# Final RMS norm: sum of squares taken from the transposed token rows on ScalarE instead of through TensorE

A Trainium2 kernel in raw Bass, reviewed for correctness before it was run.

## The reference

~~~python
import math
import jax
import jax.numpy as jnp
from jax import lax
import numpy as np
D_MODEL = 1024
BATCH = 1
SEQ = 256
DEPTH = 2
DEC_BATCH = 8
DEC_SEQ = 4
PAST_LEN = 2048
PAGE_SIZE = 128
N_MIXERS = 2
N_MLSTM_LAYERS = (DEPTH + 1) // 2
N_CMLP_LAYERS = DEPTH // 2
MLSTM_PROJ = 2
MLSTM_INNER = MLSTM_PROJ * D_MODEL
MLSTM_HEADS = 4
MLSTM_HEAD_DIM = MLSTM_INNER // MLSTM_HEADS
QKV_BLOCK = 4
N_QKV_BLOCKS = MLSTM_INNER // QKV_BLOCK
CONV_WIDTH = 4
MLSTM_CHUNK = 64
STAB_INIT = -1e30
CMLP_CHUNK = 128
CMLP_HIDDEN = 4 * D_MODEL
CMLP_HALF = CMLP_HIDDEN // 2
CMLP_GROUPS = 8
CMLP_GROUP_DIM = CMLP_HALF // CMLP_GROUPS
MOE_GROUPS = 4
MOE_EXPERTS_PER_GROUP = 8
MOE_TOP_GROUPS = 1
MOE_TOP_K = 2
MOE_HIDDEN = 512
kernel_name = 'mlstm_gmlp_hier_moe_decoder_step'
def rms_norm(x, g, eps=1e-6):
    xf = x.astype(jnp.float32)
    y = xf * lax.rsqrt(jnp.mean(xf * xf, axis=-1, keepdims=True) + eps)
    return (y * g.astype(jnp.float32)).astype(x.dtype)
def layer_norm(x, w, b, eps=1e-5):
    xf = x.astype(jnp.float32)
    mu = jnp.mean(xf, axis=-1, keepdims=True)
    var = jnp.mean(jnp.square(xf - mu), axis=-1, keepdims=True)
    y = (xf - mu) * lax.rsqrt(var + eps) * w.astype(jnp.float32) + b.astype(jnp.float32)
    return y.astype(x.dtype)
def head_layer_norm(h, w, eps=1e-5):
    mu = jnp.mean(h, axis=-1, keepdims=True)
    var = jnp.mean(jnp.square(h - mu), axis=-1, keepdims=True)
    return (h - mu) * lax.rsqrt(var + eps) * w.astype(jnp.float32)
def causal_depthwise_conv(x_ext, w, b, out_len):
    y = x_ext[:, 0:out_len] * w[0]
    for j in range(1, CONV_WIDTH):
        y = y + x_ext[:, j:j + out_len] * w[j]
    return y + b
def headwise_proj(t, w):
    bsz, s, _ = t.shape
    y = jnp.einsum('bsnc,ncd->bsnd', t.reshape(bsz, s, N_QKV_BLOCKS, QKV_BLOCK), w)
    return y.reshape(bsz, s, MLSTM_INNER)
def mlstm_chunk_step(carry, inp):
    c_prev, n_prev, m_prev = carry
    q, k, v, ig, lf = inp
    length = q.shape[2]
    bcum = jnp.cumsum(lf, axis=-1)
    causal = jnp.tril(jnp.ones((length, length), dtype=bool))
    log_d = jnp.where(causal, bcum[..., :, None] - bcum[..., None, :] + ig[..., None, :], -jnp.inf)
    m_inter = bcum + m_prev[..., None]
    m_t = jnp.maximum(m_inter, jnp.max(log_d, axis=-1))
    s = jnp.einsum('bhld,bhsd->bhls', q, k) * jnp.exp(log_d - m_t[..., None])
    inter = jnp.exp(m_inter - m_t)
    num = jnp.einsum('bhls,bhsv->bhlv', s, v) + inter[..., None] * jnp.einsum('bhld,bhdv->bhlv', q, c_prev)
    den = jnp.sum(s, axis=-1) + inter * jnp.einsum('bhld,bhd->bhl', q, n_prev)
    h = num / jnp.maximum(jnp.abs(den), jnp.exp(-m_t))[..., None]
    m_new = m_t[..., -1]
    w = jnp.exp(bcum[..., -1:] - bcum + ig - m_new[..., None])
    decay = jnp.exp(bcum[..., -1] + m_prev - m_new)
    wk = w[..., None] * k
    c_new = decay[..., None, None] * c_prev + jnp.einsum('bhld,bhlv->bhdv', wk, v)
    n_new = decay[..., None] * n_prev + jnp.sum(wk, axis=2)
    return (c_new, n_new, m_new), h
def mlstm_cell(q, k, v, ig, lf, c0, n0, m0):
    bsz, s = q.shape[0], q.shape[1]
    length = math.gcd(s, MLSTM_CHUNK)
    nc = s // length
    def to_chunks(t):
        t = t.reshape((bsz, nc, length) + t.shape[2:])
        return jnp.swapaxes(jnp.moveaxis(t, 1, 0), 2, 3)
    carry0 = (c0.astype(jnp.float32), n0.astype(jnp.float32), m0.astype(jnp.float32))
    xs = (to_chunks(q), to_chunks(k), to_chunks(v), to_chunks(ig), to_chunks(lf))
    (c1, n1, m1), hs = lax.scan(mlstm_chunk_step, carry0, xs)
    h = jnp.transpose(hs, (1, 0, 3, 2, 4)).reshape(bsz, s, MLSTM_HEADS, MLSTM_HEAD_DIM)
    return h, c1, n1, m1
def mlstm_mixer(x, conv_buf, c0, n0, m0, p, j):
    bsz, s, _ = x.shape
    xm, z = jnp.split(x @ p['mlstm_w_up'][j], 2, axis=-1)
    x_ext = jnp.concatenate([conv_buf.astype(xm.dtype), xm], axis=1)
    xc = jax.nn.silu(causal_depthwise_conv(x_ext, p['mlstm_conv_w'][j], p['mlstm_conv_b'][j], s))
    q = headwise_proj(xc, p['mlstm_w_q'][j])
    k = headwise_proj(xc, p['mlstm_w_k'][j])
    v = headwise_proj(xm, p['mlstm_w_v'][j])
    qkv = jnp.concatenate([q, k, v], axis=-1)
    ig = (qkv @ p['mlstm_w_ig'][j] + p['mlstm_b_ig'][j]).astype(jnp.float32)
    lf = jax.nn.log_sigmoid((qkv @ p['mlstm_w_fg'][j] + p['mlstm_b_fg'][j]).astype(jnp.float32))
    def heads(t):
        return t.astype(jnp.float32).reshape(bsz, s, MLSTM_HEADS, MLSTM_HEAD_DIM)
    h, c1, n1, m1 = mlstm_cell(heads(q), heads(k) * (MLSTM_HEAD_DIM ** -0.5), heads(v), ig, lf, c0, n0, m0)
    h = head_layer_norm(h, p['mlstm_hn_w'][j]).reshape(bsz, s, MLSTM_INNER).astype(x.dtype)
    h = (h + p['mlstm_skip'][j] * xc) * jax.nn.silu(z)
    new_conv = x_ext[:, x_ext.shape[1] - (CONV_WIDTH - 1):]
    return h @ p['mlstm_w_down'][j], new_conv, c1, n1, m1
def chunk_mlp_mixer(x, p, j):
    bsz, s, _ = x.shape
    zz = jax.nn.gelu(x @ p['cmlp_w_in'][j] + p['cmlp_b_in'][j])
    u, v = jnp.split(zz, 2, axis=-1)
    v = layer_norm(v, p['cmlp_ln_w'][j], p['cmlp_ln_b'][j])
    pad = (-s) % CMLP_CHUNK
    nc = (s + pad) // CMLP_CHUNK
    vp = jnp.pad(v, ((0, 0), (0, pad), (0, 0))).reshape(bsz, nc, CMLP_CHUNK, CMLP_GROUPS, CMLP_GROUP_DIM)
    causal = jnp.tril(jnp.ones((CMLP_CHUNK, CMLP_CHUNK), dtype=bool))
    ws = jnp.where(causal, p['cmlp_w_s'][j], jnp.zeros_like(p['cmlp_w_s'][j]))
    bias = jnp.swapaxes(p['cmlp_b_s'][j], 0, 1)[None, None, :, :, None]
    mixed = jnp.einsum('gts,bcsgd->bctgd', ws, vp) + bias
    mixed = mixed.reshape(bsz, nc * CMLP_CHUNK, CMLP_HALF)[:, :s]
    return (u * mixed) @ p['cmlp_w_out'][j] + p['cmlp_b_out'][j], v
def hier_moe(x, p, i):
    g_prob = jax.nn.softmax((x @ p['moe_w_rg'][i] + p['moe_b_rg'][i]).astype(jnp.float32), axis=-1)
    g_w, g_idx = lax.top_k(g_prob, MOE_TOP_GROUPS)
    g_onehot = jax.nn.one_hot(g_idx[:, 0], MOE_GROUPS, dtype=jnp.float32)
    e_logits = (jnp.einsum('td,gde->tge', x, p['moe_w_re'][i]) + p['moe_b_re'][i]).astype(jnp.float32)
    e_sel = jnp.einsum('tg,tge->te', g_onehot, e_logits)
    e_top, e_idx = lax.top_k(e_sel, MOE_TOP_K)
    e_w = jax.nn.softmax(e_top, axis=-1) * g_w
    within = jnp.sum(jax.nn.one_hot(e_idx, MOE_EXPERTS_PER_GROUP, dtype=jnp.float32) * e_w[..., None], axis=1)
    combine = (g_onehot[:, :, None] * within[:, None, :]).astype(x.dtype)
    y = jnp.zeros_like(x)
    for g in range(MOE_GROUPS):
        a = jnp.einsum('td,edf->tef', x, p['moe_w_gate'][i, g])
        b = jnp.einsum('td,edf->tef', x, p['moe_w_up'][i, g])
        hg = jax.nn.silu(a) * b * combine[:, g, :, None]
        y = y + jnp.einsum('tef,efd->td', hg, p['moe_w_down'][i, g])
    return y
def run_trunk(x, conv_buf, c0, n0, m0, p):
    new_c, new_n, new_m, new_conv, new_v = [], [], [], [], []
    ja = 0
    jb = 0
    for i in range(DEPTH):
        h = rms_norm(x, p['norm_mix'][i])
        if i % N_MIXERS == 0:
            out, cb, c1, n1, m1 = mlstm_mixer(h, conv_buf[ja], c0[ja], n0[ja], m0[ja], p, ja)
            new_c.append(c1)
            new_n.append(n1)
            new_m.append(m1)
            new_conv.append(cb)
            ja += 1
        else:
            out, v = chunk_mlp_mixer(h, p, jb)
            new_v.append(v)
            jb += 1
        x = x + out
        h = rms_norm(x, p['norm_ffn'][i])
        x = x + hier_moe(h.reshape(-1, D_MODEL), p, i).reshape(x.shape)
    y = rms_norm(x, p['norm_final'])
    return y, jnp.stack(new_c), jnp.stack(new_n), jnp.stack(new_m), jnp.stack(new_conv), jnp.stack(new_v)
def setup_inputs(seed: int = 0) -> dict:
    key = jax.random.key(seed)
    ks = iter(jax.random.split(key, 48))
    def nrm(shape, scale):
        return scale * jax.random.normal(next(ks), shape, jnp.float32)
    NA, NC = N_MLSTM_LAYERS, N_CMLP_LAYERS
    H, DH, E = MLSTM_HEADS, MLSTM_HEAD_DIM, MLSTM_INNER
    NG, EPG, F = MOE_GROUPS, MOE_EXPERTS_PER_GROUP, MOE_HIDDEN
    inp = {}
    inp['x_prompt'] = nrm((BATCH, SEQ, D_MODEL), 1.0)
    inp['x_sample'] = nrm((DEC_BATCH, DEC_SEQ, D_MODEL), 1.0)
    inp['state_mlstm_C'] = nrm((NA, DEC_BATCH, H, DH, DH), 0.1)
    inp['state_mlstm_n'] = nrm((NA, DEC_BATCH, H, DH), 0.1)
    inp['state_mlstm_m'] = nrm((NA, DEC_BATCH, H), 0.5)
    inp['state_mlstm_conv'] = nrm((NA, DEC_BATCH, CONV_WIDTH - 1, E), 1.0)
    inp['norm_mix'] = 1.0 + nrm((DEPTH, D_MODEL), 0.01)
    inp['norm_ffn'] = 1.0 + nrm((DEPTH, D_MODEL), 0.01)
    inp['norm_final'] = 1.0 + nrm((D_MODEL,), 0.01)
    inp['mlstm_w_up'] = nrm((NA, D_MODEL, 2 * E), D_MODEL ** -0.5)
    inp['mlstm_conv_w'] = nrm((NA, CONV_WIDTH, E), CONV_WIDTH ** -0.5)
    inp['mlstm_conv_b'] = nrm((NA, E), 0.01)
    inp['mlstm_w_q'] = nrm((NA, N_QKV_BLOCKS, QKV_BLOCK, QKV_BLOCK), QKV_BLOCK ** -0.5)
    inp['mlstm_w_k'] = nrm((NA, N_QKV_BLOCKS, QKV_BLOCK, QKV_BLOCK), QKV_BLOCK ** -0.5)
    inp['mlstm_w_v'] = nrm((NA, N_QKV_BLOCKS, QKV_BLOCK, QKV_BLOCK), QKV_BLOCK ** -0.5)
    inp['mlstm_w_ig'] = nrm((NA, 3 * E, H), (3 * E) ** -0.5)
    inp['mlstm_b_ig'] = nrm((NA, H), 0.1)
    inp['mlstm_w_fg'] = nrm((NA, 3 * E, H), (3 * E) ** -0.5)
    inp['mlstm_b_fg'] = jnp.linspace(3.0, 6.0, H, dtype=jnp.float32)[None, :] + nrm((NA, H), 0.01)
    inp['mlstm_skip'] = 1.0 + nrm((NA, E), 0.01)
    inp['mlstm_hn_w'] = 1.0 + nrm((NA, H, DH), 0.01)
    inp['mlstm_w_down'] = nrm((NA, E, D_MODEL), E ** -0.5)
    inp['cmlp_w_in'] = nrm((NC, D_MODEL, CMLP_HIDDEN), D_MODEL ** -0.5)
    inp['cmlp_b_in'] = nrm((NC, CMLP_HIDDEN), 0.01)
    inp['cmlp_ln_w'] = 1.0 + nrm((NC, CMLP_HALF), 0.01)
    inp['cmlp_ln_b'] = nrm((NC, CMLP_HALF), 0.01)
    inp['cmlp_w_s'] = nrm((NC, CMLP_GROUPS, CMLP_CHUNK, CMLP_CHUNK), CMLP_CHUNK ** -0.5)
    inp['cmlp_b_s'] = 1.0 + nrm((NC, CMLP_GROUPS, CMLP_CHUNK), 0.1)
    inp['cmlp_w_out'] = nrm((NC, CMLP_HALF, D_MODEL), CMLP_HALF ** -0.5)
    inp['cmlp_b_out'] = nrm((NC, D_MODEL), 0.01)
    inp['moe_w_rg'] = nrm((DEPTH, D_MODEL, NG), D_MODEL ** -0.5)
    inp['moe_b_rg'] = nrm((DEPTH, NG), 0.01)
    inp['moe_w_re'] = nrm((DEPTH, NG, D_MODEL, EPG), D_MODEL ** -0.5)
    inp['moe_b_re'] = nrm((DEPTH, NG, EPG), 0.01)
    inp['moe_w_gate'] = nrm((DEPTH, NG, EPG, D_MODEL, F), D_MODEL ** -0.5)
    inp['moe_w_up'] = nrm((DEPTH, NG, EPG, D_MODEL, F), D_MODEL ** -0.5)
    inp['moe_w_down'] = nrm((DEPTH, NG, EPG, F, D_MODEL), F ** -0.5)
    return inp
def reference(x_prompt, x_sample, state_mlstm_C, state_mlstm_n, state_mlstm_m, state_mlstm_conv,
              norm_mix, norm_ffn, norm_final,
              mlstm_w_up, mlstm_conv_w, mlstm_conv_b, mlstm_w_q, mlstm_w_k, mlstm_w_v,
              mlstm_w_ig, mlstm_b_ig, mlstm_w_fg, mlstm_b_fg, mlstm_skip, mlstm_hn_w, mlstm_w_down,
              cmlp_w_in, cmlp_b_in, cmlp_ln_w, cmlp_ln_b, cmlp_w_s, cmlp_b_s, cmlp_w_out, cmlp_b_out,
              moe_w_rg, moe_b_rg, moe_w_re, moe_b_re, moe_w_gate, moe_w_up, moe_w_down):
    p = {
        'norm_mix': norm_mix, 'norm_ffn': norm_ffn, 'norm_final': norm_final,
        'mlstm_w_up': mlstm_w_up, 'mlstm_conv_w': mlstm_conv_w, 'mlstm_conv_b': mlstm_conv_b,
        'mlstm_w_q': mlstm_w_q, 'mlstm_w_k': mlstm_w_k, 'mlstm_w_v': mlstm_w_v,
        'mlstm_w_ig': mlstm_w_ig, 'mlstm_b_ig': mlstm_b_ig, 'mlstm_w_fg': mlstm_w_fg, 'mlstm_b_fg': mlstm_b_fg,
        'mlstm_skip': mlstm_skip, 'mlstm_hn_w': mlstm_hn_w, 'mlstm_w_down': mlstm_w_down,
        'cmlp_w_in': cmlp_w_in, 'cmlp_b_in': cmlp_b_in, 'cmlp_ln_w': cmlp_ln_w, 'cmlp_ln_b': cmlp_ln_b,
        'cmlp_w_s': cmlp_w_s, 'cmlp_b_s': cmlp_b_s, 'cmlp_w_out': cmlp_w_out, 'cmlp_b_out': cmlp_b_out,
        'moe_w_rg': moe_w_rg, 'moe_b_rg': moe_b_rg, 'moe_w_re': moe_w_re, 'moe_b_re': moe_b_re,
        'moe_w_gate': moe_w_gate, 'moe_w_up': moe_w_up, 'moe_w_down': moe_w_down,
    }
    bp = x_prompt.shape[0]
    conv0 = jnp.zeros((N_MLSTM_LAYERS, bp, CONV_WIDTH - 1, MLSTM_INNER), x_prompt.dtype)
    c0 = jnp.zeros((N_MLSTM_LAYERS, bp, MLSTM_HEADS, MLSTM_HEAD_DIM, MLSTM_HEAD_DIM), jnp.float32)
    n0 = jnp.zeros((N_MLSTM_LAYERS, bp, MLSTM_HEADS, MLSTM_HEAD_DIM), jnp.float32)
    m0 = jnp.full((N_MLSTM_LAYERS, bp, MLSTM_HEADS), STAB_INIT, jnp.float32)
    y_prompt, c_p, n_p, m_p, conv_p, _v_p = run_trunk(x_prompt, conv0, c0, n0, m0, p)
    y_sample, c_s, n_s, m_s, conv_s, v_s = run_trunk(x_sample, state_mlstm_conv, state_mlstm_C,
                                                     state_mlstm_n, state_mlstm_m, p)
    return (y_prompt, y_sample, c_p, n_p, m_p, conv_p, c_s, n_s, m_s, conv_s, v_s)
_drawn_inputs = setup_inputs
def setup_inputs(seed=0):
    import zlib
    import numpy as np
    out = dict(_drawn_inputs(seed))
    spreads = {}
    factors = {'norm_final': 200.0,
     'mlstm_skip': 13.224,
     'cmlp_b_in': 4.905,
     'cmlp_ln_w': 92.288,
     'cmlp_ln_b': 103.658,
     'cmlp_b_out': 37.951,
     'norm_ffn': 3.085,
     'mlstm_conv_b': 2.74,
     'mlstm_hn_w': 6.447,
     'moe_b_rg': 6.121,
     'moe_b_re': 3.138,
     'cmlp_b_s': 3.954}
    for name, (base, spread) in spreads.items():
        noise = np.random.default_rng([zlib.crc32(name.encode()), seed]).standard_normal(out[name].shape)
        drawn = base * np.exp(spread * noise) if base else spread * noise
        out[name] = jnp.asarray(drawn.astype(out[name].dtype))
    for name, factor in factors.items():
        out[name] = (out[name] * factor).astype(out[name].dtype)
    return out
~~~

## The kernel before

This version passed the check below.

Parts that the change does not touch are left out, as marked.

~~~python
from contextlib import ExitStack
import concourse.bass as bass
from concourse import mybir
F32 = mybir.dt.float32
BF16 = mybir.dt.bfloat16
I32 = mybir.dt.int32
ALU = mybir.AluOpType
ACT = mybir.ActivationFunctionType
AX = mybir.AxisListType
P = 128
D = 1024
KD = D // P
NPROMPT = 256
NB = 8
SB = 4
NS = NB * SB
NT = NPROMPT + NS
TOK = [(0, 128), (128, 128), (256, NS)]
INNER = 2048
KI = INNER // P
H = 4
DH = INNER // H
MH = DH // P
XE = 3 + NPROMPT + NB * 7
XS = 3 + NPROMPT
KSCALE = DH ** -0.5
G = 4
EPG = 8
NE = G * EPG
F = 512
MF = F // P
CAP = 32
ROUNDS = NT // CAP
QUAD = 4 * CAP
QUADS = NE // 4
TURNS = QUADS // 2
SCATTER = (3, 6, 7)
TOKROW = (3, 4, 5, 3)
SLOT = (2, 3, 0, 1, 8, 9, 6, 7, 4, 5)
PAGES = 24
PAGE_SLOT = [SLOT[n if n < 10 else n - 10 if n < 20 else n - 16] for n in range(PAGES)]
PAGE_USES = [[n for n in range(PAGES) if PAGE_SLOT[n] == slot] for slot in range(10)]
WORK = 9000
HIGH = WORK + 10 * 4096
FINAL = ((0, 1), (2, 4), (5, 3))
CG = 8
PAGE = 4096
RING = 6
NEG = -1.0e30
ZLAG = 9
UPD = [(5, 6, 1, 2)[n % 4] for n in range(28)] + [5, 6, 5, 6]
UPD_BEFORE = [max([m for m in range(n) if UPD[m] == UPD[n]], default=None) for n in range(32)]
SPREAD = (1, 2, 3, 0)
EARLIER = 1024.0
def build(nc, A, O):
    with ExitStack() as ctx:
        def sb(name, shape, dt=F32):
            return ctx.enter_context(nc.sbuf_tensor(name, shape, dt))
        sems = {}
        def s(name):
            if name not in sems:
                sems[name] = ctx.enter_context(nc.semaphore("s_" + name))
# ... lines 63 to 66 left out
                n *= d
            v = t[:, off:off + n]
            if len(dims) == 1:
                return v
            if len(dims) == 2:
                return v.rearrange("p (a b) -> p a b", b=dims[1])
            return v.rearrange("p (a b c) -> p a b c", b=dims[1], c=dims[2])
        B = [ctx.enter_context(nc.psum_tensor(f"bank{i}", [P, 512], F32)) for i in range(8)]
        xT = sb("xT", [P, KD, NT])
        hT = sb("hT", [P, KD, NT])
        ident = sb("ident", [P, P])
        ones = sb("ones", [P, P])
        beforeb = sb("beforeb", [P, P], BF16)
        onesb = sb("onesb", [P, P], BF16)
        gpk = sb("gpk", [P, 2, KD])
        bmask = sb("bmask", [P, 32])
        vecs = sb("vecs", [P, 192])
        wr = sb("wr", [P, 2, KD, 36])
        rbias = sb("rbias", [P, 2, 36])
        rows = sb("rows", [P, NT])
        small = sb("small", [P, 64])
        eps6, eps5 = small[:, 0:1], small[:, 1:2]
        rden = small[:, 2:5]
        dden = small[:, 5:8]
        slotw = small[:, 8:20]
        mvsd = small[:, 20:32]
        gfold = small[:, 50:58]
        xss, xstd, xrstd = small[:, 20:23], small[:, 23:26], small[:, 26:29]
        placew = small[:, 38:50]
        lnst = small[:, 32:38]
        table = sb("table", [1, 8], I32)
        arena = sb("arena", [P, HIGH + 2 * NT])
        ring0 = WORK + 2 * PAGE
        ring = arena[:, ring0:ring0 + RING * PAGE].rearrange("p (s f) -> p s f", f=PAGE)
        pool10 = arena[:, WORK:HIGH].rearrange("p (s f) -> p s f", f=PAGE)
        after = ring0 + RING * PAGE
        scratch = arena[:, HIGH:HIGH + 2 * NT]
        stdv, rstd = scratch[:, 0:NT], scratch[:, NT:2 * NT]
        xms = at(scratch, 0, KI, NS)
        wif = at(arena, 14256, 48, 8)
        nT = at(arena, 14640, MH, 32)
        catA = arena[0:4, 14768:14768 + NT + 8 + NS]
        tm = at(arena, 15096, 3, 12)
        decb = at(arena, 15132, H, NB)
        ibc = at(arena, 15164, H, NS)
        decn = arena[0:NB, 15292:15292 + H]
        m0 = arena[0:4, 15296:15296 + NB]
        gb = arena[0:4, 15304:15306]
        nst = arena[0:1, 15306:15306 + DH]
        nrow = arena[0:NB, after + 4608:after + 4608 + 2 * DH].rearrange("p (i d) -> p i d", i=2)
        gfinal = arena[:, ring0:ring0 + D]
        xe = at(arena, 4608, KI, XE)
        xc = at(arena, 0, KI, NT)
        qT = at(arena, 9648, KI, NT)
        kT = at(arena, after, KI, NT)
# ... lines 122 to 160 left out
        posq = rows[:, 172:178]
        rs = rows[:, 178:181]
        xtk = at(arena, 0, 2, D)
        sel = at(arena, 2048, 2, 3, QUAD)
        tokrow = at(arena, 2816, 4, NT)
        wpair = at(arena, 3968, 2, 2, NT)
        lgT = at(arena, 5120, NT)
        ysb = at(arena, 5408, 2, F)
        sg = at(arena, 6432, 2, F)
        xts = arena[0:NS, 6432:6432 + D]
        hxT = at(arena, 7456, 2, MF * 64)
        rt = at(arena, 7968, 980)
        wpart = at(rt, 0, 2, NT)
        Mb = rt[:, 0:48].bitcast(BF16).rearrange("p (j e) -> p j e", j=3)
        xq = [hT[:].rearrange("p k t -> p (k t)")[:, KD * QUAD * i:KD * QUAD * (i + 1)]
              .rearrange("p (k c) -> p k c", k=KD) for i in range(2)]
        uT = at(arena, 0, KI, NT)
        vT = at(arena, 4608, KI, NT)
        lnwb = at(arena, 4608, 2, INNER)
        vtk = at(arena, 9216, 3, INNER)
        raw_ws = at(arena, 9216, CG, P)
        wsT = at(arena, 15360, CG, P)
        beside = HIGH - PAGE
        bsb = at(arena, beside, CG, P)
        wsS = at(arena, beside + 1024, CG, NS)
        rep = at(arena, beside + 1280, 32)
        mixt = at(arena, beside + 1312, NT)
        bnst = at(arena, beside + 1600, 3, 4 * 6)
        mvc = at(arena, beside + 1672, 3, 2)
        scaled = at(arena, beside + 1680, 2, NT)
        sqx = at(arena, 0, KD, NT)
        xsq = at(arena, 0, 3, D)
        ytok = at(arena, 0, 3, D)
        V = {}
        vec_rows = [("norm_mix", 16), ("norm_ffn", 16), ("norm_final", 8), ("mlstm_conv_w", 64), ("mlstm_conv_b", 16),
                    ("cmlp_b_out", 8), ("mlstm_skip", 16), ("mlstm_hn_w", 16), ("cmlp_b_in", 32)]
        c = 0
        for name, n in vec_rows:
            V[name] = c
            c += n
        def vec(name, k):
            return vecs[:, V[name] + k:V[name] + k + 1]
        NORM = [V["norm_mix"], V["norm_ffn"], V["norm_mix"] + 8, V["norm_ffn"] + 8, V["norm_final"]]
        place = {}
        count = [0] * RING
        for key, slots in (("up", [0, 1, 2, 0]), ("z", [2, 0, 1, 3]),
                           ("down", [4, 5, 2, 3]), ("in", [0, 1, 2, 3, 4, 5, 0, 1]), ("out", [2, 3, 4, 5])):
            for j, slot in enumerate(slots):
                count[slot] += 1
                place[key, j] = (slot, 16 * count[slot])
        def page(key, j):
            return ring[:, place[key, j][0], :]
        def landed(eng, key, j):
            slot, n = place[key, j]
            eng.wait_ge(s(f"page_landed{slot}"), n)
        def expert_page(n):
            slot = PAGE_SLOT[n]
            return slot, pool10[:, slot, :].rearrange("p (k f) -> p k f", k=MF if n % 6 >= 4 else KD)
        def state(t, q):
            return t[0, q % NB, q // NB].rearrange("(i p) v -> p i v", p=P)
        def cview(q):
# ... lines 222 to 229 left out
        def _(sp):
# ... lines 231 to 241 left out
            def load_state(q):
                sp.dma_start(cview(q), state(A["state_mlstm_C"], q)).then_inc(s(f"c_landed{q % 6}"), 16)
            for j, (t0, n) in enumerate(TOK):
                src = A["x_prompt"][0, t0:t0 + n, :] if j < 2 else A["x_sample"].rearrange("b s n -> (b s) n")
                sp.dma_start(xtok[0:n, j, :], src).then_inc(s("x_landed" if j else "x_landed0"), 16)
            def load_rows(name, n):
# ... lines 248 to 323 left out
            for j in range(8):
# ... lines 325 to 330 left out
                if j == 3:
                    sp.wait_ge(s("moe_add"), last * (2 * KD) + 2 * KD)
                    sp.dma_start(raw_ws, A["cmlp_w_s"][0].rearrange("g t s -> t g s")).then_inc(s("ws_landed"), 16)
                    sp.dma_start(bsb.rearrange("p g t -> p (g t)"),
# ... lines 335 to 432 left out
        def _(act):
# ... lines 434 to 446 left out
            def norm(n):
                act.wait_ge(s("ss"), n // 2)
                act.activation(stdv, B[7][:, 0:NT], ACT.Sqrt, bias=eps6, scale=1.0 / D).then_inc(s("std"), 1)
            act.wait_ge(s("consts"), 7)
            act.activation(small[0:1, 60:61], small[0:1, 61:62], ACT.Sqrt)
            for j, (_, n) in enumerate(TOK):
                act.wait_ge(s("x_landed" if j else "x_landed0"), 32 if j else 16)
                act.activation(xsq[0:n, j, :], xtok[0:n, j, :], ACT.Square, accum_out=xss[0:n, j:j + 1]).then_inc(s("xss"), 1)
            act.wait_ge(s("xss"), 3)
            act.activation(xstd, xss, ACT.Sqrt, bias=eps6, scale=1.0 / D).then_inc(s("std"), 1)
            for i in range(2):
                get(rbias[:, i, 0:G], A["moe_b_rg"][i:i + 1].to_broadcast([P, G]))
# ... lines 459 to 486 left out
            act.wait_ge(s("gates_pe"), 1)
            act.activation(gt[0:4, 1, :], B[0][0:4, 0:NT], ACT.Identity, bias=gb[:, 0:1]).then_inc(s("gates_act"), 1)
            act.activation(gt[0:4, 2, :], B[1][0:4, 0:NT], ACT.Identity, bias=gb[:, 1:2]).then_inc(s("gates_act"), 1)
            act.wait_ge(s("gates_dve"), 1)
            act.activation(gt[0:4, 4, :], gt[0:4, 3, :], ACT.Exp, scale=-1.0).then_inc(s("gates_act"), 1)
            act.wait_ge(s("gates_act"), 4)
            act.wait_ge(s("consts"), 3)
            act.activation(gt[0:4, 3, :], gt[0:4, 4, :], ACT.Ln, bias=ones[0:4, 0:1]).then_inc(s("gates_act"), 1)
            act.wait_ge(s("gates_pe"), 2)
            for j, (_, n) in enumerate(TOK):
                b = B[2][0:n, 128 * j:128 * j + 128]
                act.activation(tm[0:n, j, 0:4], b[:, 0:4], ACT.Copy).then_inc(s("tm"), 1)
                act.activation(tm[0:n, j, 4:8], b[:, 32:36], ACT.Exp, scale=-1.0).then_inc(s("tm"), 1)
                act.activation(tm[0:n, j, 8:12], b[:, 96:100], ACT.Exp).then_inc(s("tm"), 1)
            act.activation(decn[:], B[3][0:NB, 0:H], ACT.Exp).then_inc(s("tm"), 1)
            act.wait_ge(s("tm"), 10)
            for h in range(H):
# ... lines 504 to 512 left out
                act.activation(ew[0:NS, 384:416], B[0][0:NS, 256:288], ACT.Exp, scale=-1.0,
                               bias=tm[0:NS, 2, h:h + 1]).then_inc(s("e_ready"), 1)
                act.wait_ge(s("v_mm"), h + 1)
                if h > 0:
# ... lines 517 to 552 left out
                act.wait_ge(s("rden"), 2 * h + 2)
                act.activation(hhs[h][0:NS], B[4][0:NS, :], ACT.Copy, scale=rden[0:NS, 2:3]).then_inc(s("hh"), 1)
            for m in range(KI):
                act.wait_ge(s("z_mm"), m + 1)
                act.activation(zs[:, m, :], B[m % 4][:, 0:NT], ACT.Silu).then_inc(s("zs"), 1)
                if m == 3:
                    act.wait_ge(s("mv"), 12)
                    act.activation(mvsd, mvsd, ACT.Sqrt, bias=eps5).then_inc(s("hsd"), 1)
            def table_of(func):
                act.activation(small[0:1, 60:61], small[0:1, 61:62], func)
            def moe(L, base):
                for m in range(KD):
                    if m == KD - 1:
                        table_of(ACT.Sqrt)
                    act.wait_ge(s(("down_add", "out_add")[L]), m + 1)
                    act.activation(hT[:, m, :], xT[:, m, :], ACT.Square).then_inc(s("sq"), 1)
                act.wait_ge(s("logits_mm"), L + 1)
                act.activation(lgT[64:65, :], B[7][64:65, 0:NT], ACT.Sqrt, bias=eps6[64:65], scale=1.0 / D) \
                    .then_inc(s("lgT"), 1)
                table_of(ACT.Exp)
                act.wait_ge(s("rs"), L + 1)
                for n in range(6):
                    c, j = divmod(n, 3)
                    t = TOK[j][1]
                    act.wait_ge(s("xt_tr"), 6 * L + n + 1)
                    act.activation(rows_of(j).rearrange("t (k p) -> t k p", k=KD)[:, :, 64 * c:64 * c + 64],
                                   B[n][0:t, :].rearrange("t (p k) -> t k p", k=KD), ACT.Copy, scale=rs[0:t, j:j + 1]) \
                        .then_inc(s("xtk"), 1)
                act.wait_ge(s("router_dve"), 2 * L + 2)
# ... lines 582 to 598 left out
                last = act.value_load(table[0:1, L:L + 1], min_val=TURNS - 1, max_val=ROUNDS * TURNS - 1)
                with act.Fori(1, last + 1) as b:
                    quad((b + base) * 2)
                    quad((b + base) * 2 + 1)
                return base + last
            last = moe(0, 0)
            table_of(ACT.Sqrt)
            for k in range(KD):
                act.wait_ge(s("moe_add"), last * (2 * KD) + (KD + k + 1))
                act.activation(hT[:, k, :], xT[:, k, :], ACT.Copy, scale=vecs[:, NORM[2] + k:NORM[2] + k + 1]) \
                    .then_inc(s("hg"), 1)
            for k in range(KD):
                act.activation(sqx[:, k, :], xT[:, k, :], ACT.Square).then_inc(s("sq"), 1)
            norm(2)
            table_of(ACT.Gelu_apprx_tanh)
            for m in range(2 * KI):
                act.wait_ge(s("in_scaled"), m + 1)
                dst = vT[:, m, :] if m < KI else uT[:, m - KI, :]
                act.activation(dst, scaled[:, m % 2, :], ACT.Gelu_apprx_tanh,
                               bias=vec("cmlp_b_in", (m + KI) % (2 * KI))).then_inc(s("gelu"), 1)
                if m == KI + 3:
                    for j, (_, n) in enumerate(TOK):
                        act.wait_ge(s("mv"), 12 + j + 1)
                        act.activation(mvc[0:n, j, 1:2], mvc[0:n, j, 1:2], ACT.Sqrt, bias=eps5[0:n]) \
                            .then_inc(s("hsd"), 1)
            last = moe(1, last + 1)
            table_of(ACT.Sqrt)
            for k in range(KD):
                act.wait_ge(s("moe_add"), last * (2 * KD) + (KD + k + 1))
                act.activation(hT[:, k, :], xT[:, k, :], ACT.Square).then_inc(s("sq"), 1)
            act.wait_ge(s("ss"), 2)
            act.activation(lgT[64:65, :], B[7][64:65, 0:NT], ACT.Sqrt, bias=eps6[64:65], scale=1.0 / D) \
                .then_inc(s("lgT"), 1)
        @block.tensor
        def _(pe):
            mm, tr = pe.matmul, pe.transpose
            def sum_squares(n, k):
                pe.wait_ge(s("sq"), KD * (n - 1) + k + 1)
                ins = mm(B[7][:, 0:NT], ones[:], (hT, sqx)[n == 2][:, k, :], start=(k == 0), stop=(k == KD - 1),
                         skip_group_check=True)
                if k == KD - 1:
                    ins.then_inc(s("ss"), 1)
            def keep_busy(bank, n):
                for _ in range(n):
                    mm(B[bank][:, :], onesb[:], onesb[:, 0:1].to_broadcast([P, 512]), start=True, stop=True)
            pe.wait_ge(s("consts"), 1)
            keep_busy(7, 18)
            pe.wait_ge(s("consts"), 2)
            pe.wait_ge(s("x_landed0"), 16)
            pe.wait_ge(s("x_landed"), 32)
            for k in range(KD):
                if k >= 2:
                    pe.wait_ge(s("xT"), k - 1)
                for j, (t0, n) in enumerate(TOK):
                    ins = tr(B[k % 2][:, t0:t0 + n], xtok[0:n, j, 128 * k:128 * k + 128], ident[0:n, 0:n])
                ins.then_inc(s("x_tr"), 1)
                if k == 2:
                    pe.wait_ge(s("gmix_landed"), 16)
                    tr(B[2][:, 0:16], raw_vec[0:16, 0, :], ident[0:16, 0:16])
                if k == 4:
                    pe.wait_ge(s("xrstd"), 1)
                    for j, (t0, n) in enumerate(TOK):
                        ins = mm(B[3][:, t0:t0 + n], xrstd[0:n, j:j + 1].to_broadcast([n, P]), ident[0:n, 0:n],
                                 start=True, stop=True)
                    ins.then_inc(s("raw_tr"), 1)
            def small_weights():
                pe.wait_ge(s("raw_landed"), 16 * (3 + 2 + 4 + 3 + 4))
                pe.wait_ge(s("vec_landed"), 16 * (len(vec_rows) - 1))
                tr(B[7][:, 192:320], raw_vec[:, 0, :], ident[:])
                tr(B[7][:, 320:384], raw_vec[0:64, 1, :], ident[0:64, 0:64])
                for i in range(4):
                    ins = tr(B[7][:, 48 * i:48 * i + 48], raw_qkv[0:48].rearrange("m (p d) -> m p d", d=4)[:, :, i],
                             ident[0:48, 0:48])
                ins.then_inc(s("raw_tr"), 1)
                for n in range(8):
                    ins = tr(B[4][:, 48 * n:48 * n + 48],
                             raw_if[0:48, n // 4, :].rearrange("t (p h) -> t p h", h=4)[:, :, n % 4], ident[0:48, 0:48])
                for i in range(MH):
                    ins = tr(B[4][:, 384 + 32 * i:416 + 32 * i], nraw[0:32, 128 * i:128 * i + 128], ident[0:32, 0:32])
                ins.then_inc(s("raw_tr"), 1)
                for e in range(8):
                    ins = tr(B[5][:, 64 * e:64 * e + 64], raw_re[0:64].rearrange("m (p e) -> m p e", e=8)[:, :, e],
                             ident[0:64, 0:64])
                ins.then_inc(s("raw_tr"), 1)
                for g in range(4):
                    ins = tr(B[6][:, 16 * g:16 * g + 16], raw_rg[0:16].rearrange("m (p g) -> m p g", g=4)[:, :, g],
                             ident[0:16, 0:16])
                for m in range(KI):
                    ins = tr(B[6][:, 64 + 24 * m:88 + 24 * m], raw_conv[0:24, 128 * m:128 * m + 128], ident[0:24, 0:24])
                ins.then_inc(s("raw_tr"), 1)
            def dense(key, groups, per, width, kt, rhs, done, freed, first=None, after=None):
# ... lines 690 to 707 left out
            def router_behind(L):
                def tile(k):
                    if k == 0:
                        pe.wait_ge(s("raw_out"), 6)
                    pe.wait_ge(s("sq"), KD * (2 * L) + k + 1)
                    mm(B[7][0:36, 0:NT], wr[:, L, k, :], xT[:, k, :], start=(k == 0), stop=(k == KD - 1),
                       skip_group_check=True)
# ... lines 715 to 723 left out
                return after
            dense("up", 4, 4, 512, KD, lambda k: hT[:, k, :], "xm_mm", lambda m: pe.wait_ge(s("xm_out"), 3 * m + 3),
                  first=normed(0), after=lambda m: small_weights() if m == 0 else None)
            pe.wait_ge(s("raw_out"), 5)
# ... lines 728 to 788 left out
            for j, (t0, n) in enumerate(TOK):
                tr(B[2][0:n, 128 * j:128 * j + 128], rows[:, t0:t0 + n], ident[:])
            tr(B[3][0:NB, 0:H], catA[0:4, NT:NT + 8], ident[0:4, 0:4]).then_inc(s("gates_pe"), 1)
            pe.wait_ge(s("tm"), 10)
            pe.wait_ge(s("masks"), 2)
# ... lines 794 to 881 left out
            def hidden(m):
# ... lines 883 to 889 left out
                ins.then_inc(s("hn_tr"), 1)
            dense("z", 4, 4, 512, KD, lambda k: hT[:, k, :], "z_mm", lambda m: pe.wait_ge(s("zs"), m + 1),
                  after=lambda m: hidden(m - ZLAG) if m >= ZLAG else None)
            for m in range(KI - ZLAG, KI):
# ... lines 894 to 896 left out
            def moe(L, base):
                pe.wait_ge(s("lgT"), 2 * L + 2)
                for j, (t0, t) in enumerate(TOK):
                    ins = tr(B[6][0:t, 65 * j:65 * j + 65], lgT[0:65, t0:t0 + t], ident[0:65, 0:65])
                ins.then_inc(s("router_pe"), 1)
                for n in range(6):
                    c, j = divmod(n, 3)
# ... lines 904 to 913 left out
                for j, (_, t) in enumerate(TOK):
                    ins = mm(B[7][:, 96:128], onesb[0:t, :], Mb[0:t, j, :], start=(j == 0), stop=(j == 2))
                ins.then_inc(s("router_pe"), 1)
                keep_busy(6, 9)
                def gather(q, buf):
# ... lines 919 to 960 left out
                def scatter(q, buf):
                    for m in range(KD):
# ... lines 963 to 965 left out
                        if m >= 3:
                            pe.wait_ge(s("moe_add"), q * KD + (m - 2))
                        mm(B[SCATTER[m % 3]][:, 0:NT], ysb[:, m // 4, 128 * (m % 4):128 * (m % 4) + 128],
                           wpair[:, buf, m // 4, :], start=True, stop=True).then_inc(s("scatter_mm"), 1)
# ... lines 970 to 980 left out
                def quad(q, turn, h, first=False):
# ... lines 982 to 988 left out
                    if not first:
                        pe.wait_ge(s("moe_add"), q * KD)
                    gather(q + 1, 1 - h)
                    gate_up(q, turn, h, 1)
# ... lines 993 to 1016 left out
            def behind(m):
                if m == 0:
                    pe.wait_ge(s("moe_add"), last * (2 * KD) + 2 * KD - 2)
                    for k in range(KD):
                        sum_squares(2, k)
                v_by_token(m)
                if m == 24:
# ... lines 1024 to 1034 left out
            def v_by_token(m):
                c = (m - 5) // 4
                if m == 5:
                    pe.wait_ge(s("std"), 2)
                    pe.wait_ge(s("ws_landed"), 32)
                    for g in range(CG):
                        ins = tr(B[4 + g // 4][:, 128 * (g % 4):128 * (g % 4) + 128], raw_ws[:, g, :], ident[:])
                        if g % 4 == 3:
                            ins.then_inc(s("ws_tr"), 1)
                    pe.wait_ge(s("ws_out"), 2)
                if m in (5, 9, 13, 17):
                    pe.wait_ge(s("gelu"), 4 * c + 4)
                    for j, (t0, t) in enumerate(TOK):
                        n = 3 * c + j
                        if n >= 4:
                            pe.wait_ge(s("vtk"), n - 3)
                        for i in range(4):
                            ins = tr(B[4 + n % 4][0:t, 128 * i:128 * i + 128], vT[:, 4 * c + i, t0:t0 + t], ident[:])
                        ins.then_inc(s("vtok_mm"), 1)
            dense("in", 8, 4, 512, KD, lambda k: hT[:, k, :], "in_mm", lambda m: pe.wait_ge(s("in_scaled"), m + 1),
                  first=lambda k: pe.wait_ge(s("hg"), k + 1), after=behind)
            mix(KI - 1)
            pe.wait_ge(s("gelu"), 2 * KI)
            dense("out", 4, 2, 256, KI, lambda k: uT[:, k, :], "out_mm", lambda m: pe.wait_ge(s("out_add"), m + 1),
                  first=lambda k: pe.wait_ge(s("mixed"), k + 1), after=router_behind(1))
            last = moe(1, last + 1)
            def final_rows(m, j):
                t0, t = TOK[j]
                return tr(B[FINAL[j][m // 4]][0:t, 128 * (m % 4):128 * (m % 4) + 128], xT[:, m, t0:t0 + t], ident[:])
            for m in range(KD):
                pe.wait_ge(s("moe_add"), last * (2 * KD) + (KD + m + 1))
                final_rows(m, 0)
                final_rows(m, 1)
            for k in range(KD):
                sum_squares(4, k)
            for m in range(KD):
                ins = final_rows(m, 2)
            ins.then_inc(s("x_tr"), 1)
            pe.wait_ge(s("lgT"), 5)
            for j, (t0, t) in enumerate(TOK):
                ins = tr(B[6][0:t, 65 * j:65 * j + 65], lgT[0:65, t0:t0 + t], ident[0:65, 0:65])
            ins.then_inc(s("router_pe"), 1)
        @block.vector
        def _(dve):
            chain = [0]
            def link(ins):
                chain[0] += 1
                ins.then_inc(s("dve_chain"), 1)
                dve.wait_ge(s("dve_chain"), chain[0])
            tt, ts, stt, copy = dve.tensor_tensor, dve.tensor_scalar, dve.scalar_tensor_tensor, dve.tensor_copy
            def raw_copies(n, copies):
                dve.wait_ge(s("raw_tr"), n)
                for dst, src in copies:
                    ins = copy(dst, src)
                ins.then_inc(s("raw_out"), 1)
            for k in range(KD):
                dve.wait_ge(s("x_tr"), k + 1)
                copy(xT[:, k, :], B[k % 2][:, 0:NT]).then_inc(s("xT"), 1)
                if k == 3:
                    dve.wait_ge(s("std"), 1)
                    dve.reciprocal(xrstd, xstd).then_inc(s("xrstd"), 1)
            raw_copies(1, [(vecs[:, 0:16], B[2][:, 0:16])])
            dve.wait_ge(s("raw_out"), 1)
            dve.wait_ge(s("xT"), KD)
            for k in range(KD):
                stt(hT[:, k, :], xT[:, k, :], vecs[:, NORM[0] + k:NORM[0] + k + 1], B[3][:, 0:NT], ALU.mult, ALU.mult) \
                    .then_inc(s("h_norm"), 1)
            raw_copies(2, [(vecs[:, 16:192], B[7][:, 208:384]), (wqkv, B[7][:, 0:192].rearrange("p (i m) -> p i m", i=4))])
            raw_copies(3, [(wif[:].rearrange("p t n -> p n t"), B[4][:, 0:384].rearrange("p (n t) -> p n t", n=8)),
# ... lines 1104 to 1118 left out
            W = XE - 3
# ... lines 1120 to 1183 left out
            for h in range(H):
# ... lines 1185 to 1223 left out
                def prompt_denominators():
                    dve.wait_ge(s("num_mm"), 2 * h + 1)
                    for j in range(2):
                        link(ts(dden[:, j:j + 1], B[3][:, j:j + 1], -1.0, None, ALU.mult))
                        link(stt(dden[:, j:j + 1], dden[:, j:j + 1], tm[:, j, 4 + h:5 + h], B[3][:, j:j + 1],
                                 ALU.max, ALU.max))
                    dve.reciprocal(rden[:, 0:2], dden[:, 0:2]).then_inc(s("rden"), 1)
                parts(0)
                parts(1)
# ... lines 1233 to 1249 left out
                link(stt(dden[0:NS, 2:3], dden[0:NS, 2:3], tm[0:NS, 2, 4 + h:5 + h], B[3][0:NS, 2:3],
                         ALU.max, ALU.max))
                dve.reciprocal(rden[0:NS, 2:3], dden[0:NS, 2:3]).then_inc(s("rden"), 1)
            def hh(h, j):
                return hhp[h][:, j, :] if j < 2 else hhs[h][0:NS]
# ... lines 1255 to 1282 left out
            for m in range(KD):
                dve.wait_ge(s("down_mm"), m + 1)
                tt(xT[:, m, :], xT[:, m, :], B[m % 4][:, 0:NT], ALU.add).then_inc(s("down_add"), 1)
            def moe(L, base):
                def v3(o, n):
# ... lines 1288 to 1308 left out
                dve.wait_ge(s("logits_mm"), L + 1)
                copy(lgT[0:36, :], B[7][0:36, 0:NT]).then_inc(s("lgT"), 1)
                link(dve.memset(lt, 0.0))
                if L == 0:
                    dve.wait_ge(s("iota"), 4)
                    link(ts(place0[:, 1:2], place0[:, 0:1], 64.0, -128.0, ALU.is_ge, ALU.mult))
                    link(stt(place0[:, 1:2], place0[:, 0:1], 64.0, place0[:, 1:2], ALU.add, ALU.add))
                dve.wait_ge(s("router_pe"), 2 * L + 1)
                dve.reciprocal(rs[:, 0:2], B[6][:, 64:130:65])
                dve.reciprocal(rs[0:NS, 2:3], B[6][0:NS, 194:195]).then_inc(s("rs"), 1)
                dve.wait_ge(s("rs"), L + 1)
                for j, (_, n) in enumerate(TOK):
                    ins = stt(lt[0:n, j, :], B[6][0:n, 65 * j:65 * j + 36], rs[0:n, j:j + 1], rbias[0:n, L, :],
# ... lines 1322 to 1343 left out
                link(dve.tensor_reduce(ix6, tmp6.rearrange("p n j e -> p (n j) e"), AX.X, ALU.add))
                dve.wait_ge(s("router_pe"), 2 * L + 2)
                link(tt(tmp6, M01, B[7][:, 0:96].rearrange("p (j e) -> p j e", j=3).unsqueeze(1)
                        .to_broadcast([P, 2, 3, NE]), ALU.mult))
# ... lines 1348 to 1404 left out
                def add_outputs(q):
                    for m in range(KD):
                        dve.wait_ge(s("scatter_mm"), q * KD + (m + 1))
                        tt(xT[:, m, :], xT[:, m, :], B[SCATTER[m % 3]][:, 0:NT], ALU.add).then_inc(s("moe_add"), 1)
                def quad(q, buf, first=False):
                    step = q * 9
# ... lines 1411 to 1439 left out
            copy(rep[0:4, :].rearrange("p (b s) -> p b s", s=SB), ident[0:4, 0:4].unsqueeze(1).to_broadcast([4, NB, SB])) \
                .then_inc(s("masks"), 1)
            dve.wait_ge(s("std"), 2)
            link(dve.reciprocal(rstd, stdv))
            def in_scaled(m):
# ... lines 1445 to 1463 left out
            def layer_norm(j):
                n = TOK[j][1]
                dve.wait_ge(s("ln_landed"), 32)
                dve.wait_ge(s("hsd"), 1 + j + 1)
                link(dve.reciprocal(mvc[0:n, j, 1:2], mvc[0:n, j, 1:2]))
                link(ts(vtk[0:n, j, :], vtk[0:n, j, :], mvc[0:n, j, 0:1], mvc[0:n, j, 1:2], ALU.subtract, ALU.mult))
                link(tt(vtk[0:n, j, :], vtk[0:n, j, :], lnwb[0:n, 0, :], ALU.mult))
# ... lines 1471 to 1481 left out
                dve.wait_ge(s("gelu"), KI + m + 1)
                link(tt(mixt[:, 0:256].rearrange("p (j t) -> p j t", j=2), B[4 + m % 4][:, 0:256].rearrange("p (j t) -> p j t", j=2),
                        bsb[:, g, :].unsqueeze(1).to_broadcast([P, 2, P]), ALU.add))
                link(tt(mixt[:, 256:NT].rearrange(bs, s=SB), B[4 + m % 4][:, 256:NT].rearrange(bs, s=SB),
                        bsb[:, g, 0:SB].unsqueeze(1).to_broadcast([P, NB, SB]), ALU.add))
                tt(uT[:, m, :], uT[:, m, :], mixt, ALU.mult).then_inc(s("mixed"), 1)
                dve.wait_ge(s("mixed"), m + 1)
            for m in range(2 * KI):
                in_scaled(m)
                if m == 5:
                    spatial_weights()
                if m in (5, 9, 13, 17):
                    values((m - 5) // 4)
                if m in (20, 22, 24):
                    layer_norm((m - 20) // 2)
                if m == 24:
                    sample_weights()
                if m >= 27:
                    for n in range(3 * (m - 27), 3 * (m - 27) + 3):
                        mixed(n)
            mixed(KI - 1)
            link(dve.memset(lgT[32:64], 0.0))
            for m in range(KD):
                dve.wait_ge(s("out_mm"), m + 1)
                stt(xT[:, m, :], B[m % 4][:, 0:NT], vec("cmlp_b_out", m), xT[:, m, :], ALU.add, ALU.add) \
                    .then_inc(s("out_add"), 1)
            moe(1, last + 1)
            dve.wait_ge(s("router_pe"), 5)
            dve.reciprocal(rs[:, 0:2], B[6][:, 64:130:65])
            dve.reciprocal(rs[0:NS, 2:3], B[6][0:NS, 194:195]).then_inc(s("rs"), 1)
            dve.wait_ge(s("rs"), 3)
            dve.wait_ge(s("x_tr"), KD + 1)
            dve.wait_ge(s("gpk_landed"), 32)
            for n in range(6):
                j, c = divmod(n, 2)
                t = TOK[j][1]
                stt(ytok[0:t, j, 512 * c:512 * c + 512], B[FINAL[j][c]][0:t, :], rs[0:t, j:j + 1],
                    gfinal[0:t, 512 * c:512 * c + 512], ALU.mult, ALU.mult).then_inc(s("y_ready"), 1)
def sample_view_all(xe, first=0):
    return xe[:, :, XS:XE].rearrange("p m (b x) -> p m b x", x=7)[:, :, :, first:first + 3]
_INS = ["x_prompt", "x_sample", "state_mlstm_C", "state_mlstm_n", "state_mlstm_m", "state_mlstm_conv",
        "norm_mix", "norm_ffn", "norm_final", "mlstm_w_up", "mlstm_conv_w", "mlstm_conv_b", "mlstm_w_q", "mlstm_w_k",
        "mlstm_w_v", "mlstm_w_ig", "mlstm_b_ig", "mlstm_w_fg", "mlstm_b_fg", "mlstm_skip", "mlstm_hn_w",
        "mlstm_w_down", "cmlp_w_in", "cmlp_b_in", "cmlp_ln_w", "cmlp_ln_b", "cmlp_w_s", "cmlp_b_s", "cmlp_w_out",
        "cmlp_b_out", "moe_w_rg", "moe_b_rg", "moe_w_re", "moe_b_re", "moe_w_gate", "moe_w_up", "moe_w_down"]
_OUTS = [("y_p", (1, NPROMPT, D)), ("y_s", (NB, SB, D)), ("C_p", (1, 1, H, DH, DH)), ("n_p", (1, 1, H, DH)),
         ("m_p", (1, 1, H)), ("conv_p", (1, 1, 3, INNER)), ("C_s", (1, NB, H, DH, DH)), ("n_s", (1, NB, H, DH)),
         ("m_s", (1, NB, H)), ("conv_s", (1, NB, 3, INNER)), ("v_s", (1, NB, SB, INNER))]
def kernel(**inputs):
    import numpy as _np
    import concourse.bacc as _bacc
    from concourse import mybir as _mybir
    from concourse.bass_utils import run_bass_kernel_spmd as _run
    nc = _bacc.Bacc("TRN2", target_bir_lowering=False, num_devices=1, dynamic_dma_scratch_size=1024)
    arrays, ins, outs = {}, {}, {}
    for name in _INS:
        a = _np.ascontiguousarray(inputs[name])
        arrays[f"in_{name}"] = a
        ins[name] = nc.dram_tensor(f"in_{name}", a.shape, _mybir.dt.from_np(a.dtype), kind="ExternalInput").ap()
    for name, shape in _OUTS:
        outs[name] = nc.dram_tensor(f"out_{name}", shape, F32, kind="ExternalOutput").ap()
    build(nc, ins, outs)
    r = _run(nc, [arrays], core_ids=[0])
    return tuple(r.results[0][f"out_{name}"] for name, _ in _OUTS)
~~~

## The change

The last RMS norm no longer squares `xT` feature-major, sums it with a ones matmul into `B[7]`, and transposes the result back to tokens. TensorE transposes `xT` into the `FINAL` banks as before. ScalarE then squares each half row straight from PSUM with `accum_out`, VectorE adds the two halves, ScalarE takes the root, and VectorE takes the reciprocal and scales. The 256 prompt tokens and the 32 sample tokens go through separately, so the prompt rows can be scaled while the sample rows are still being squared.

~~~diff
--- before.py
+++ after.py
@@ -90,8 +90,9 @@
         dden = small[:, 5:8]
         slotw = small[:, 8:20]
         mvsd = small[:, 20:32]
         gfold = small[:, 50:58]
+        fss, ftot, fstd = small[:, 20:26], small[:, 26:29], small[:, 8:11]
         xss, xstd, xrstd = small[:, 20:23], small[:, 23:26], small[:, 26:29]
         placew = small[:, 38:50]
         lnst = small[:, 32:38]
         table = sb("table", [1, 8], I32)
@@ -190,8 +191,9 @@
         scaled = at(arena, beside + 1680, 2, NT)
         sqx = at(arena, 0, KD, NT)
         xsq = at(arena, 0, 3, D)
         ytok = at(arena, 0, 3, D)
+        squares = hT[:].rearrange("p k t -> p (k t)")[:, 0:2 * F].rearrange("p (a f) -> p a f", a=2)
         V = {}
         vec_rows = [("norm_mix", 16), ("norm_ffn", 16), ("norm_final", 8), ("mlstm_conv_w", 64), ("mlstm_conv_b", 16),
                     ("cmlp_b_out", 8), ("mlstm_skip", 16), ("mlstm_hn_w", 16), ("cmlp_b_in", 32)]
         c = 0
@@ -622,14 +624,19 @@
                         act.activation(mvc[0:n, j, 1:2], mvc[0:n, j, 1:2], ACT.Sqrt, bias=eps5[0:n]) \
                             .then_inc(s("hsd"), 1)
             last = moe(1, last + 1)
             table_of(ACT.Sqrt)
-            for k in range(KD):
-                act.wait_ge(s("moe_add"), last * (2 * KD) + (KD + k + 1))
-                act.activation(hT[:, k, :], xT[:, k, :], ACT.Square).then_inc(s("sq"), 1)
-            act.wait_ge(s("ss"), 2)
-            act.activation(lgT[64:65, :], B[7][64:65, 0:NT], ACT.Sqrt, bias=eps6[64:65], scale=1.0 / D) \
-                .then_inc(s("lgT"), 1)
+            for n, (j, c) in enumerate(((0, 0), (1, 0), (0, 1), (1, 1), (2, 0), (2, 1))):
+                m = TOK[j][1]
+                act.wait_ge(s("x_tr"), KD + n // 2 + 1)
+                act.activation(squares[0:m, n % 2, :], B[FINAL[j][c]][0:m, :], ACT.Square,
+                               accum_out=fss[0:m, 2 * j + c:2 * j + c + 1]).then_inc(s("sq"), 1)
+                if n == 3:
+                    act.wait_ge(s("rs"), 3)
+                    act.activation(fstd[:, 0:2], ftot[:, 0:2], ACT.Sqrt, bias=eps6, scale=1.0 / D).then_inc(s("std"), 1)
+            act.wait_ge(s("rs"), 4)
+            act.activation(fstd[0:NS, 2:3], ftot[0:NS, 2:3], ACT.Sqrt, bias=eps6[0:NS], scale=1.0 / D) \
+                .then_inc(s("std"), 1)
         @block.tensor
         def _(pe):
             mm, tr = pe.matmul, pe.transpose
             def sum_squares(n, k):
@@ -1063,18 +1070,14 @@
                 return tr(B[FINAL[j][m // 4]][0:t, 128 * (m % 4):128 * (m % 4) + 128], xT[:, m, t0:t0 + t], ident[:])
             for m in range(KD):
                 pe.wait_ge(s("moe_add"), last * (2 * KD) + (KD + m + 1))
                 final_rows(m, 0)
-                final_rows(m, 1)
-            for k in range(KD):
-                sum_squares(4, k)
+                ins = final_rows(m, 1)
+                if m % 4 == 3:
+                    ins.then_inc(s("x_tr"), 1)
             for m in range(KD):
                 ins = final_rows(m, 2)
             ins.then_inc(s("x_tr"), 1)
-            pe.wait_ge(s("lgT"), 5)
-            for j, (t0, t) in enumerate(TOK):
-                ins = tr(B[6][0:t, 65 * j:65 * j + 65], lgT[0:65, t0:t0 + t], ident[0:65, 0:65])
-            ins.then_inc(s("router_pe"), 1)
         @block.vector
         def _(dve):
             chain = [0]
             def link(ins):
@@ -1505,19 +1508,24 @@
                 dve.wait_ge(s("out_mm"), m + 1)
                 stt(xT[:, m, :], B[m % 4][:, 0:NT], vec("cmlp_b_out", m), xT[:, m, :], ALU.add, ALU.add) \
                     .then_inc(s("out_add"), 1)
             moe(1, last + 1)
-            dve.wait_ge(s("router_pe"), 5)
-            dve.reciprocal(rs[:, 0:2], B[6][:, 64:130:65])
-            dve.reciprocal(rs[0:NS, 2:3], B[6][0:NS, 194:195]).then_inc(s("rs"), 1)
-            dve.wait_ge(s("rs"), 3)
-            dve.wait_ge(s("x_tr"), KD + 1)
             dve.wait_ge(s("gpk_landed"), 32)
+            dve.wait_ge(s("sq"), 3 * KD + 4)
+            tt(ftot[:, 0:2], fss[:, 0:4:2], fss[:, 1:4:2], ALU.add).then_inc(s("rs"), 1)
+            dve.wait_ge(s("std"), 3)
+            link(dve.reciprocal(rs[:, 0:2], fstd[:, 0:2]))
             for n in range(6):
                 j, c = divmod(n, 2)
                 t = TOK[j][1]
+                if n == 4:
+                    dve.wait_ge(s("std"), 4)
+                    link(dve.reciprocal(rs[0:NS, 2:3], fstd[0:NS, 2:3]))
                 stt(ytok[0:t, j, 512 * c:512 * c + 512], B[FINAL[j][c]][0:t, :], rs[0:t, j:j + 1],
                     gfinal[0:t, 512 * c:512 * c + 512], ALU.mult, ALU.mult).then_inc(s("y_ready"), 1)
+                if n == 1:
+                    dve.wait_ge(s("sq"), 3 * KD + 6)
+                    tt(ftot[0:NS, 2:3], fss[0:NS, 4:5], fss[0:NS, 5:6], ALU.add).then_inc(s("rs"), 1)
 def sample_view_all(xe, first=0):
     return xe[:, :, XS:XE].rearrange("p m (b x) -> p m b x", x=7)[:, :, :, first:first + 3]
 _INS = ["x_prompt", "x_sample", "state_mlstm_C", "state_mlstm_n", "state_mlstm_m", "state_mlstm_conv",
         "norm_mix", "norm_ffn", "norm_final", "mlstm_w_up", "mlstm_conv_w", "mlstm_conv_b", "mlstm_w_q", "mlstm_w_k",
~~~

## The check

The check is the build for the chip, then a run in the instruction-level simulator with its race detector on. The run must end, and the outputs must be finite and agree with the reference within bounds. The ways it can end:

A. it passes
B. a data race: two accesses to the same memory (SBUF, PSUM or DRAM) that nothing orders, a PSUM bank conflict among them
C. a semaphore race: a wait that different increments can meet, or an increment or clear that is not ordered with a wait and can change what the wait sees
D. deadlock or hang: instructions wait on each other for ever, whether the build finds the cycle, the simulator stops, or the run times out
E. NaN or inf turns up in an output or on the way
F. wrong values: finite, but they differ from the reference by more than the check allows
G. a read of memory that was never written or still holds another tile's data, or an access out of bounds
H. the build refuses the kernel: no space, an operand or instruction that the hardware rules do not allow, or a check of the builder such as low-precision accumulation
I. the chip stops the program with an error

## The review, before the run

**Semaphore counts.**
- `x_tr`: 8 increments at the start (`KD`). The tail adds one at m=3, one at m=7 and one after the sample rows, reaching 11. ScalarE waits for `KD + n // 2 + 1`, which is 9,9,10,10,11,11. The tile order (0,0),(1,0),(0,1),(1,1),(2,0),(2,1) matches: m=3 completes banks 0 and 2, m=7 completes banks 1 and 4, and the last increment completes 5 and 3.
- `sq`: moe(0), `sqx` and moe(1) give 24. The removed `sum_squares(4, k)` also started from `3 * KD`. The tail adds 6, and VectorE waits for 28 and 30.
- `std`: 1 from the first norm and 1 from `norm(2)`; the tail raises it to 3 and 4.
- `rs`: 2 after both MoE layers; the tail raises it to 3 and 4, and ScalarE waits for exactly these.
- In the code shown, each of these semaphores is incremented by one engine only.

**Deadlock.** The chain is squares 0–3, `sq` 28, `rs` 3, root, `std` 3, scaling n=0,1. After the root, ScalarE goes on to squares 4,5 without needing VectorE. Then `sq` 30, `rs` 4, `std` 4, n=4. There is no cycle. `gpk_landed` is waited on earlier than before, but its load is unchanged.

**PSUM banks.**
- TensorE fills 1 and 4 while ScalarE reads 0 and 2, then fills 5 and 3 while ScalarE reads 0, 2, 1 and 4.
- VectorE first reads a FINAL bank after `sq` 28, when ScalarE has left 0, 1, 2 and 4. It reads 5 and 3 only after `std` 4.
- The PSUM page says even two readers collide in one bank and quadrant; no pair overlaps here.
- Bank 3 is `SCATTER[0]`. The sample transposes follow the wait for the last `moe_add`, so its last add is done.
- Bank 5 lost the indirect ordering through `sq`. It is now protected by `moe_add` and TensorE's own earlier waits on the last quad. That quad's body is partly unseen, but its results feed the scatter.

**Buffers.**
- `squares` is columns 0–1023 of flat `hT`, the same bytes as `xq[0]`. The old code wrote `hT` after the first add of the last quad. The new write waits for `x_tr` 9, behind the fourth add and all earlier TensorE reads.
- `ytok` covers `xtk`, `sel` and part of `tokrow`. VectorE reaches it through `sq` 28, which follows `x_tr` 10, so TensorE's gathers are over.
- `fss` (20:26) and `ftot` (26:29) reuse `mvsd`, last needed in the mLSTM mixer. `fstd` (8:11) reuses `slotw`; its ScalarE write follows `rs` 3, after VectorE's MoE work.

**Values.**
- `fss` column 2j+c. `fss[:, 0:4:2]` + `fss[:, 1:4:2]` adds columns (0,2) to (1,3), giving tiles 0 and 1. Columns 4 and 5 give the samples on 32 partitions.
- All 128 partitions of columns 0–3 are written before use. Scale `1.0 / D` and `eps6` match the reference.
- `accum_out` is used as in the opening `xss`, as a plain result.
- Reads after writes on VectorE are closed by `link(dve.reciprocal(...))`; ScalarE's `ftot` reads wait on `rs`.
- Operand shapes agree ([128,2] and [32,1]), and a [m,512] activation reads one bank.

**Least trusted place.** `squares[0:m, n % 2, :]` is written by n=0 and again by n=2, and by n=1 and n=3, all on ScalarE with no semaphore between. The `x_tr` wait of n=2 does not depend on n=0. Tiles 4 and 5 are covered, because ScalarE's wait for `rs` 3 follows `sq` 28. The bytes are never read, and ScalarE is a strict FIFO, so values cannot suffer. Only a detector that demands a semaphore for write after write on one engine would object. The kernel's mandatory same-engine waits are reads after writes, such as `act.wait_ge(s("xss"), 3)`. This looks acceptable.

Chances: A 74%, B 14%, C 2%, D 3%, E 1%, F 3%, G 1%, H 2%, I 0%.

Forecast: A.

## The result

The version failed with a data race.

~~~text
RaceCondition: Single-core race (core 0)
WRITE(hT) without proper synchronization with prior op WRITE(hT) which is Activation instruction #429, but this WRITE is only synchronized with Activation instructions through #427.
Prior Instruction I-1566 : ACT Activation wait:S[s_x_tr]>=9 out=[dt.float32@hT_set:[[2304, 128], [1, 512]], dt.float32@small_set+20:[[64, 128], [1, 1]]] in=[dt.float32@bank0_set:[[512, 128], [1, 512]], 0, 1, 0] func=ActivationFunctionType.Square  update:S[s_sq]++1
Current Instruction I-1570 : ACT Activation wait:S[s_x_tr]>=10 out=[dt.float32@hT_set:[[2304, 128], [1, 512]], dt.float32@small_set+21:[[64, 128], [1, 1]]] in=[dt.float32@bank1_set:[[512, 128], [1, 512]], 0, 1, 0] func=ActivationFunctionType.Square  update:S[s_sq]++1
~~~

## The repair

A later version passed the same check. Against the failing version:

~~~diff
--- before.py
+++ after.py
@@ -186,19 +186,20 @@
         wsS = at(arena, beside + 1024, CG, NS)
         rep = at(arena, beside + 1280, 32)
         mixt = at(arena, beside + 1312, NT)
         bnst = at(arena, beside + 1600, 3, 4 * 6)
         mvc = at(arena, beside + 1672, 3, 2)
         scaled = at(arena, beside + 1680, 2, NT)
         sqx = at(arena, 0, KD, NT)
         xsq = at(arena, 0, 3, D)
         ytok = at(arena, 0, 3, D)
-        squares = hT[:].rearrange("p k t -> p (k t)")[:, 0:2 * F].rearrange("p (a f) -> p a f", a=2)
+        squares = hT[:].rearrange("p k t -> p (k t)")[:, 0:4 * F].rearrange("p (a f) -> p a f", a=4)
+        squares2 = at(arena, 3968, 2, F)
         V = {}
         vec_rows = [("norm_mix", 16), ("norm_ffn", 16), ("norm_final", 8), ("mlstm_conv_w", 64), ("mlstm_conv_b", 16),
                     ("cmlp_b_out", 8), ("mlstm_skip", 16), ("mlstm_hn_w", 16), ("cmlp_b_in", 32)]
         c = 0
         for name, n in vec_rows:
             V[name] = c
             c += n
         def vec(name, k):
             return vecs[:, V[name] + k:V[name] + k + 1]
@@ -622,19 +623,19 @@
                     for j, (_, n) in enumerate(TOK):
                         act.wait_ge(s("mv"), 12 + j + 1)
                         act.activation(mvc[0:n, j, 1:2], mvc[0:n, j, 1:2], ACT.Sqrt, bias=eps5[0:n]) \
                             .then_inc(s("hsd"), 1)
             last = moe(1, last + 1)
             table_of(ACT.Sqrt)
             for n, (j, c) in enumerate(((0, 0), (1, 0), (0, 1), (1, 1), (2, 0), (2, 1))):
                 m = TOK[j][1]
                 act.wait_ge(s("x_tr"), KD + n // 2 + 1)
-                act.activation(squares[0:m, n % 2, :], B[FINAL[j][c]][0:m, :], ACT.Square,
+                act.activation(squares[0:m, n, :] if n < 4 else squares2[0:m, n - 4, :], B[FINAL[j][c]][0:m, :], ACT.Square,
                                accum_out=fss[0:m, 2 * j + c:2 * j + c + 1]).then_inc(s("sq"), 1)
                 if n == 3:
                     act.wait_ge(s("rs"), 3)
                     act.activation(fstd[:, 0:2], ftot[:, 0:2], ACT.Sqrt, bias=eps6, scale=1.0 / D).then_inc(s("std"), 1)
             act.wait_ge(s("rs"), 4)
             act.activation(fstd[0:NS, 2:3], ftot[0:NS, 2:3], ACT.Sqrt, bias=eps6[0:NS], scale=1.0 / D) \
                 .then_inc(s("std"), 1)
         @block.tensor
         def _(pe):
~~~

## Which parts matter

Each of these was run through the same check:

- only the part of the repair at lines 195 to 195 (from `squares = hT[:].rearrange("p k t -> p (k t)")[:, 0:2 * F].rearrange("p`) of the failing version: failed with a data race, as before

## Why

**The fault.** The tail of ScalarE squares six half rows out of the `FINAL` banks. The sums go to `fss` through `accum_out`. The squared elements themselves are waste and go to `squares[0:m, n % 2, :]`. `squares` has two slots of 512 columns inside `hT`, so trips n=0 and n=2 write the same bytes, and so do n=1 and n=3.

**The trips in the message.** The prior instruction waits for `s_x_tr` ≥ 9, reads `bank0` and puts its sum in `small` column 20. That is n=0: tile (0,0), `FINAL[0][0]` = 0, `fss` column 0. The current instruction waits for ≥ 10, reads `bank1` and writes column 21. That is n=2: tile (0,1), `FINAL[0][1]` = 1, `KD + 2 // 2 + 1` = 10. Both write `hT` from its first column, 512 wide.

**Why nothing orders them.** The only wait between n=0 and n=2 is on `x_tr`. TensorE raises `x_tr` to 10 after its m=7 transposes. Before those it waits for `moe_add`, which VectorE raises, and never for the `sq` increment of n=0. Reaching 10 therefore says nothing about n=0 having finished. The message says this in numbers: n=0 is Activation #429, and the waits cover Activation instructions only through #427. Program order on ScalarE alone did not satisfy the detector here. The pair n=1 and n=3 has the same shape, but the report stops at the first pair.

The old tail did not have this overlap: each `hT[:, k, :]` was written once in its loop.

**The repair.** Two lines act together. `squares` grows to four slots (`0:4 * F`, 2048 of the 2304 columns of `hT`), and the index becomes `n` for n < 4. Trips 0 to 3 then write four different places, so no pair is left to order. This removes the overlap itself and does not merely hide it from the check.

Widening alone does nothing. Run by itself it failed with a data race as before, because `n % 2` still selects only slots 0 and 1. The index change needs the widening, since slots 2 and 3 do not exist in a two-slot view; that half was not run alone.

`squares2` gives n=4 and n=5 their own place, over the old `wpair` columns. The code suggests that they did not need it. After n=3, ScalarE waits for `rs` 3, which VectorE raises only after `sq` reaches `3 * KD + 4`, that is, after squares 0 to 3 have completed. Reusing slots 0 and 1 for n=4 and n=5 looks ordered (not run). Six full slots would need 3072 columns, more than `hT` has, so separate places for all six trips do need a second buffer.

**A smaller repair (not run).** Keep two slots and place `act.wait_ge(s("sq"), 3 * KD + n - 1)` before trips 2 and 3. This waits for 25 and then 26, the completions of n=0 and n=1. It may cost a stall that the extra slots avoid.

**Not settled.** The runs do not show whether `squares2` is needed, nor whether the two-slot version with waits would pass.

## On a chip

Probably only the checker objects. In the code shown nothing reads the squared elements after the tail writes them, the sums go to separate `fss` columns, and the PSUM page of the Trainium skill calls ScalarE's queue strict FIFO. No run on a chip is shown, and no page gives a measurement of the order in which two overlapping ScalarE writes land with no wait between them.

## The review in hindsight

The review found the exact place, named both pairs of trips, and saw that "The `x_tr` wait of n=2 does not depend on n=0". It then chose A. The step that failed was: "Only a detector that demands a semaphore for write after write on one engine would object. The kernel's mandatory same-engine waits are reads after writes". The first sentence describes what the check's detector did here and was dismissed. Harmless values were taken as grounds for passing, though a race detector judges ordering.

The second sentence was assumed, and printed code speaks against it. In `mixed`, VectorE follows the product that reads `mixt` with `dve.wait_ge(s("mixed"), m + 1)`. The next trip then overwrites `mixt`, so in the printed lines that same-engine wait guards a buffer's reuse, not a later read of a result.

The opening norm does the same kind of squaring and writes `xsq[0:n, j, :]`, one slot per trip. The review used that code as precedent for `accum_out` but did not compare its slots with `n % 2`. The old `hT[:, k, :]` loop also gave each trip a slot of its own. Two slots for four trips with no completion wait between them was the departure to weigh.

Its argument that trips 4 and 5 are covered by `rs` 3 holds by the code.

## What to carry to other kernels

A throwaway output is still a write. When an instruction is kept only for its `accum_out`, count the slots of its main output against the trips that run with no completion wait between them.
When a wait is meant to order an engine's own earlier compute instruction, check that the semaphore's chain goes back through the completion of that instruction, or of a later compute instruction or drain on the same engine; a semaphore raised by another engine that waited for none of these gives no such order.
When slots are added, change the index as well: in the partial run, a wider buffer under the old `n % 2` failed as before.
